# A change to a kernel

A Trainium2 kernel in raw Bass. Each change is traced through the code before it is run; then its result is given, and at the end why.

## The inputs

From the reference program:

~~~python
D_MODEL = 2048
BATCH = 1
SEQ = 256
DEPTH = 1
N_META = 16
D_FF = 5632
FFN_RES = 0.5
EPS = 1e-6
DSA_HEADS = 8
DSA_HEAD_DIM = 128
DSA_WIDTH = DSA_HEADS * DSA_HEAD_DIM
IDX_HEADS = 16
IDX_DIM = 64
TOPK_MAX = 256
Q_BLOCK = 128
GLA_HEADS = 4
GLA_DK = 128
GLA_DV = 256
GLA_KEY_WIDTH = GLA_HEADS * GLA_DK
GLA_WIDTH = GLA_HEADS * GLA_DV
GLA_GATE_RANK = 16
GLA_TAU = 16.0
GLA_CHUNK = 64
MIX_WIDTH = DSA_WIDTH + GLA_WIDTH
IN_SPLITS = (DSA_WIDTH, DSA_WIDTH, DSA_WIDTH,
             IDX_HEADS * IDX_DIM, IDX_DIM, IDX_HEADS,
             GLA_KEY_WIDTH, GLA_KEY_WIDTH, GLA_WIDTH,
             GLA_GATE_RANK, GLA_WIDTH)
IN_WIDTH = sum(IN_SPLITS)
CHUNK = 64
D_RWKV = D_MODEL // 2
D_HGRN = D_MODEL - D_RWKV
RWKV_HEAD = 64
RWKV_HEADS = D_RWKV // RWKV_HEAD
DECAY_RANK = max(32, int(round(1.8 * D_RWKV ** 0.5 / 32)) * 32)
A_RANK = max(32, int(round(1.8 * D_RWKV ** 0.5 / 32)) * 32)
VRES_RANK = max(32, int(round(1.3 * D_RWKV ** 0.5 / 32)) * 32)
def setup_inputs(seed=0):
    out = dict(first_inputs(seed))
    for name, value in second_inputs(seed + 1).items():
        if name != "x":
            out[name + "_2"] = value
    return out
def setup_inputs(seed=0):
    import zlib
    import numpy as np
    out = dict(_drawn_inputs(seed))
    spreads = {}
    factors = {'b_gate': 8.0,
     'gla_norm_g': 3.945,
     'mix_post_g': 3.616,
     'ffn2_pre_g': 5.612,
     'ffn2_post_g': 8.0,
     'w_decay_up_2': 8.0,
     'a0_2': 6.233,
     'k_k_2': 200.0,
     'k_a_2': 5.042,
     'ln_x_w_2': 54.256,
     'ln_x_b_2': 200.0,
     'g_norm_w_2': 40.088,
     'ln_b_2': 2.809}
    for name, (base, spread) in spreads.items():
        noise = np.random.default_rng([zlib.crc32(name.encode()), seed]).standard_normal(out[name].shape)
        drawn = base * np.exp(spread * noise) if base else spread * noise
        out[name] = __import__('jax').numpy.asarray(drawn.astype(out[name].dtype))
    for name, factor in factors.items():
        out[name] = (out[name] * factor).astype(out[name].dtype)
    return out
~~~

## The kernel

This version passes the check below. Parts that the changes do not touch are left out, as marked.

~~~python
from contextlib import ExitStack
import concourse.bass as bass
from concourse import mybir
import numpy as np
ALU = mybir.AluOpType
ACT = mybir.ActivationFunctionType
AX = mybir.AxisListType
F32 = mybir.dt.float32
F32R = mybir.dt.float32r
U8 = mybir.dt.uint8
P = 128
D = 2048
DC = D // P
N_META = 16
SEQ = 256
T1 = N_META + SEQ
D_FF = 5632
FT = D_FF // P
# ... lines 19 to 21 left out
IDX_HEADS = 16
# ... lines 23 to 33 left out
        self.sem = ctx.enter_context(nc.semaphore(name))
        self.n = 0
    def on(self, instruction, by=1):
        instruction.then_inc(self.sem, by)
        self.n += by
        return instruction
class Machine:
    def __init__(self, nc, ctx):
        self.nc, self.ctx = nc, ctx
        self.signals = {}
        self.unit = 0
        self.group = 0
        self.pairs = 0
        self.squares = 0
    def sb(self, name, shape, dt=F32, ctx=None, side="left"):
        return (ctx or self.ctx).enter_context(self.nc.sbuf_tensor(name, shape, dt, side=side))
    def sig(self, name):
        if name not in self.signals:
            self.signals[name] = Signal(self.nc, self.ctx, name)
        return self.signals[name]
    def open_x(self, name):
        self.x_scope = self.ctx.enter_context(ExitStack())
        self.x_hi, self.x_lo = (self.sb(f"{name}_{part}", [P, DC, T1], F32R, self.x_scope, "right") for part in ("hi", "lo"))
# ... lines 57 to 61 left out
    def block(self):
        return self.nc.Block(no_gpsimd_drain=True)
# ... lines 64 to 73 left out
        self.base = {s: s.n for s in (self.summed, self.scaled, self.rooted)}
# ... lines 75 to 84 left out
        cleared = self.m.sig("acc_cleared")
# ... lines 86 to 113 left out
        self.m, self.h, self.T, self.gain, self.update, self.norm = m, h, T, gain, update, norm
        self.scaled, self.added = m.sig("update_scaled"), m.sig("residual_added")
        self.high, self.low = m.sig("x_high"), m.sig("x_low")
        self.base = {s: s.n for s in (self.scaled, self.added, self.high, self.low)}
    def dve(self, dve, middle):
        base = self.base
# ... lines 120 to 198 left out
        bank, start, stop = stage.bank(u)
# ... lines 200 to 220 left out
    first = 1 if feed is not None else 0
    last = max(count // 4 - 1, first)
# ... lines 223 to 235 left out
        def _(sp):
            over(sp, lambda i, u: ring.load(sp, i, u))
# ... lines 238 to 293 left out
    per_group, pairs, chunks = 1, 0, DC
# ... lines 295 to 304 left out
    def bank(self, u):
        return 0, True, True
    def tile(self, i, u):
        return self.out[:, bass.ds(4 * i + u, 1), 0:self.T].rearrange("p a t -> p (a t)")
# ... lines 309 to 344 left out
    per_group, pairs, norm, norm_rstd = 2, FT // 2, None, None
# ... lines 346 to 352 left out
        first = self.half * (FT // 2) * P
# ... lines 354 to 356 left out
    def bank(self, u):
        return u % 2, True, True
# ... lines 359 to 367 left out
        group, pair = self.g0 + u // 2, self.p0 + u // 2
# ... lines 369 to 392 left out
class Down:
    per_group, pairs = 2, 0
# ... lines 395 to 402 left out
        first = (self.half * 2 + u % 2) * self.chunks * P
# ... lines 404 to 408 left out
    def bank(self, u):
        return 0, u % 2 == 0, u % 2 == 1
    def tile(self, i, u):
        return self.y[:, bass.ds(2 * i + u // 2, 1), 0:self.T].rearrange("p a t -> p (a t)")
    def evacuate_act(self, act, i, u):
        m, group = self.m, self.g0 + u // 2
        if u % 2 == 1 and self.half == 0:
            act.wait_ge(m.units_done, self.n0 + 4 * i + u + 1 + SPLIT)
            act.activation(self.tile(i, u), m.dense_bank(group, 0)[:, 0:self.T], ACT.Copy).then_inc(m.banks_free, 1)
    def evacuate_dve(self, dve, i, u):
        m, group = self.m, self.g0 + u // 2
        if u % 2 == 1 and self.half == 1:
            dve.wait_ge(m.units_done, self.n0 + 4 * i + u + 1 + SPLIT)
            dve.tensor_tensor(self.tile(i, u), m.dense_bank(group, 0)[:, 0:self.T], self.tile(i, u),
                              ALU.add).then_inc(m.banks_free, 1)
# ... lines 424 to 430 left out
FREE_BANKS = [0, 1, 4, 5, 2, 6]
OUT_BANKS = [4, 5, 2, 6, 0, 1]
LEVELS = [64, 32, 16, 8, 4, 2, 1]
def make_masks(m, pool):
    made, full = m.sig("masks_made"), m.masks_full
    made.on(pool.memset(full[:, :, :], 0.0))
    pool.wait_ge(made.sem, made.n)
    for level, h in enumerate(LEVELS):
        view = full[:, level, :].rearrange("p (n a h) -> p n a h", a=2, h=h)[:, :, 1, :]
        made.on(pool.memset(view, 1.0))
        blocks = P // (2 * h)
        for base, sign in ((0, 1), (h - 1, -1)):
# ... lines 443 to 450 left out
def to_tokens(m, source, chunks, tiles, tokens, name):
    turned = m.sig("chunks_turned")
    bank = FREE_BANKS
    copied = [m.sig("turned_copied_act"), m.sig("turned_copied_dve")]
    groups = [(j, c) for j in range(len(tiles)) for c in range(0, chunks, 4)]
    turned0, copied0 = turned.n, [c.n for c in copied]
    with m.block() as block:
        @block.tensor
        def _(pe):
            for g, (j, c0) in enumerate(groups):
                t0, n = tiles[j]
                if g >= 4:
                    pe.wait_ge(copied[g % 2].sem, copied0[g % 2] + (g - 4) // 2 + 1)
# ... lines 464 to 467 left out
        def copy(eng, parity):
            for g, (j, c0) in enumerate(groups):
                if g % 2 == parity:
                    n = tiles[j][1]
                    dst, src = tokens[0:n, j, c0 * P:(c0 + 4) * P], m.ps[0:n, bank[g % 4], :]
                    eng.wait_ge(turned.sem, turned0 + g + 1)
# ... lines 474 to 476 left out
        def _(act):
            copy(act, 0)
        @block.vector
        def _(dve):
            copy(dve, 1)
def index_scores(m, proj, scores, scope):
# ... lines 483 to 485 left out
    keys, turned, scaled = m.sig("idx_keys_copied"), m.sig("idx_weights_turned"), m.sig("idx_weights_scaled")
    made, relued, added = m.sig("idx_logits_made"), m.sig("idx_relued"), m.sig("idx_added")
    masked = m.sig("idx_masked")
    with m.block() as block:
        @block.scalar
        def _(act):
            keys.on(act.activation(ik2[0:IDX_DIM, :], proj[0:IDX_DIM, 32, :], ACT.Copy))
            keys.on(act.activation(ik2[IDX_DIM:P, :], proj[0:IDX_DIM, 32, :], ACT.Copy))
        @block.tensor
        def _(pe):
            w = proj[IDX_DIM:IDX_DIM + IDX_HEADS, 32, :]
            for j, (t0, n) in enumerate(QUERIES):
                mm = pe.matmul(m.ps[0:n, 2, j * 32:j * 32 + IDX_HEADS], w[:, t0:t0 + n],
                               m.ident[IDX_DIM:IDX_DIM + IDX_HEADS, IDX_DIM:IDX_DIM + IDX_HEADS],
                               start=True, stop=True)
            turned.on(mm)
        @block.vector
        def _(dve):
            dve.wait_ge(turned.sem, turned.n)
            for j, (t0, n) in enumerate(QUERIES):
                scaled.on(dve.tensor_scalar(weights[0:n, j, :], m.ps[0:n, 2, j * 32:j * 32 + IDX_HEADS],
                                            float(IDX_HEADS) ** -0.5, None, ALU.mult))
    order = [(j, h) for j in range(len(QUERIES)) for h in range(IDX_HEADS)]
    made0, relued0, added0 = made.n, relued.n, added.n
    with m.block() as block:
        @block.tensor
        def _(pe):
            for x, (j, h) in enumerate(order):
                (t0, n), half = QUERIES[j], (h % 2) * IDX_DIM
                if x >= 4:
                    pe.wait_ge(relued.sem, relued0 + x - 3)
                made.on(pe.matmul(m.ps[0:n, FREE_BANKS[x % 4], 0:t0 + n], proj[half:half + IDX_DIM, 24 + h // 2, t0:t0 + n],
                                  ik2[half:half + IDX_DIM, 0:t0 + n], start=True, stop=True))
# ... lines 519 to 539 left out
        def _(pool):
            for j, (t0, n) in enumerate(QUERIES):
                acc = scores[0:n, j, 0:t0 + n]
                pool.wait_ge(added.sem, added0 + (j + 1) * IDX_HEADS)
                masked.on(pool.affine_select(out=acc, in_=acc, compare_op=ALU.is_ge, fill=MASKED, base=t0,
                                             pattern=[[-1, t0 + n]], channel_multiplier=1))
            pool.wait_ge(masked.sem, masked.n)
# ... lines 547 to 572 left out
def attend(m, proj, v_tokens, bias, o, scope):
    H = DSA_HEADS
# ... lines 575 to 578 left out
    made, biased, peaked = m.sig("attn_products"), m.sig("attn_biased"), m.sig("attn_peaks")
    exped, inverted, normed = m.sig("attn_exps"), m.sig("attn_inverted"), m.sig("attn_normed")
    turned, copied, out_made, out_copied = (m.sig("attn_turned"), m.sig("attn_turned_copied"),
                                            m.sig("attn_outputs"), m.sig("attn_outputs_copied"))
    for j, (t0, n) in enumerate(QUERIES):
# ... lines 584 to 586 left out
        base = {s: s.n for s in (made, biased, peaked, exped, inverted, normed, turned, copied, out_made,
                                 out_copied)}
        groups = [(half, i) for half in range(2) for i in range(len(keys))]
        with m.block() as block:
            @block.tensor
            def _(pe):
# ... lines 593 to 597 left out
                for g, (half, i) in enumerate(groups):
                    s0, sn = keys[i]
                    if g >= 2:
                        pe.wait_ge(copied.sem, base[copied] + g - 1)
# ... lines 602 to 606 left out
                for half in range(2):
                    pe.wait_ge(copied.sem, base[copied] + (half + 1) * len(keys))
# ... lines 609 to 639 left out
            def _(act):
# ... lines 641 to 644 left out
                for g, (half, i) in enumerate(groups):
                    sn = keys[i][1]
                    act.wait_ge(turned.sem, base[turned] + g + 1)
# ... lines 648 to 650 left out
def decay_attention(m, name, q, k, b, T, v_tokens, v0, dv_chunks, out, out0):
    H = 4
# ... lines 653 to 657 left out
    cleared = m.sig("decay_cleared")
    with ExitStack() as scope:
# ... lines 660 to 664 left out
        base = {s: s.n for s in (diff_q, diff_k, exped, q_made, k_made, paired, chosen)}
# ... lines 666 to 672 left out
        with m.block() as block:
# ... lines 674 to 692 left out
            def _(dve):
# ... lines 694 to 699 left out
                def choose(level):
                    n = T if level == L else span(level)[0]
                    dve.wait_ge(paired.sem, base[paired] + level + 1)
                    if level == 0:
                        dve.wait_ge(cleared.sem, cleared.n + 2)
# ... lines 705 to 751 left out
            def _(act):
                for level in range(L):
                    n = span(level)[0]
                    act.wait_ge(diff_q.sem, base[diff_q] + level + 1)
                    act.wait_ge(diff_k.sem, base[diff_k] + level + 1)
                    exped.on(act.activation(e[:, level % 2, :, 0:n], e[:, level % 2, :, 0:n], ACT.Exp))
# ... lines 758 to 764 left out
        base = {s: s.n for s in (exped, q_made, k_made, paired, chosen)}
        with m.block() as block:
# ... lines 767 to 799 left out
            def _(pe):
# ... lines 801 to 812 left out
                for g in range(len(tiles) * dv_chunks):
                    j, c = g // dv_chunks, g % dv_chunks
                    tn = tiles[j][1]
                    for h in range(H):
                        for i in range(j + 1):
# ... lines 818 to 823 left out
                            mm = pe.matmul(m.ps[:, OUT_BANKS[g], h * tn:(h + 1) * tn], v_tokens[0:sn, i, col:col + P],
                                           pairs, start=i == 0, stop=i == j)
                    paired.on(mm)
def gla(m, dram, proj, gates, v_tokens, scope):
    H = GLA_HEADS
    b = m.sb("gla_log_decay", [P, H, T1], ctx=scope)
    steps, made, logs = m.sig("gla_steps"), m.sig("gla_gate_logits"), m.sig("gla_logs")
    base = {s: s.n for s in (steps, made, logs)}
# ... lines 832 to 838 left out
            def _(sp):
                loaded.on(sp.dma_start(up[:, :], dram["w_gate_up"][0]), 16)
            @block.tensor
            def _(pe):
                pe.wait_ge(loaded.sem, 16)
                for h in range(H):
                    made.on(pe.matmul(m.ps[:, h, 0:T1], up[:, h * P:(h + 1) * P], proj[0:16, 16, :],
                                      start=True, stop=True))
# ... lines 847 to 861 left out
            def _(act):
                act.wait_ge(steps.sem, base[steps] + 5)
                logs.on(act.activation(size[:, :, :], size[:, :, :], ACT.Exp, scale=-1.0))
                act.wait_ge(logs.sem, base[logs] + 1)
                logs.on(act.activation(size[:, :, :], size[:, :, :], ACT.Ln, bias=1.0))
# ... lines 867 to 869 left out
        for t0, n in tiles:
            steps.on(dve.tensor_tensor_scan(b[:, h, t0:t0 + n], m.ones[:, 0:n], b[:, h, t0:t0 + n], 0.0,
                                            ALU.mult, ALU.add))
def norm_heads(m, name, o, per_head, eps, gain, gates):
    squared, summed, scaled = m.sig("head_squares"), m.sig("head_sums"), m.sig("head_norm_steps")
    rooted, gated = m.sig("head_roots"), m.sig("head_gates")
    base = {s: s.n for s in (squared, summed, scaled, rooted, gated)}
    chunks, T = o.shape[1], o.shape[2]
    heads = chunks // per_head
    cols = gain.shape[1]
    with ExitStack() as scope:
        sq = m.sb(f"{name}_head_squares", [P, chunks, T], ctx=scope)
        inv = m.sb(f"{name}_head_rstd", [P, heads, T], ctx=scope)
        with m.block() as block:
            @block.scalar
            def _(act):
                for h in range(heads):
                    part = slice(h * per_head, (h + 1) * per_head)
# ... lines 888 to 894 left out
            def _(pe):
                for h in range(heads):
                    pe.wait_ge(squared.sem, base[squared] + h + 1)
                    for c in range(per_head):
                        mm = pe.matmul(m.ps[:, h, 0:T], m.ones[:, :], sq[:, h * per_head + c, :], start=c == 0,
                                       stop=c == per_head - 1)
                    summed.on(mm)
# ... lines 902 to 916 left out
            def _(pool):
                for c in range(0, chunks, 2):
                    pair = c // (2 * per_head)
# ... lines 920 to 925 left out
D_RWKV = D // 2
PAIRS = D_RWKV // P
HEAD = 64
CHUNK = 64
# ... lines 930 to 936 left out
STEPS = [level for level in reversed(range(len(LEVELS))) if 2 * LEVELS[level] <= CHUNK]
def lane(e):
    return slice(e * HEAD, (e + 1) * HEAD)
class Masks64:
    def __init__(self, m, scope):
        n = len(STEPS)
        self.all = m.sb("masks64", [P, n + 3, CHUNK], ctx=scope)
        self.heads = m.sb("same_head", [P, P], ctx=scope)
        made, filled = m.sig("masks64_made"), m.sig("same_head_made")
        with m.block() as block:
            @block.vector
            def _(dve):
                for x, level in enumerate(STEPS + [None, None, len(LEVELS)]):
                    if level is None:
                        continue
                    for e in range(2):
                        made.on(dve.tensor_copy(self.all[lane(e), x, :], m.masks[lane(e), level, lane(e)]))
# ... lines 954 to 967 left out
        self.strict, self.causal, self.equal = n, n + 1, n + 2
    def wide(self, x):
        return self.all[:, x:x + 1, :].broadcast_to([P, PAIRS, CHUNK])
# ... lines 971 to 982 left out
    made, gated, steps = m.sig("lora_made"), m.sig("rwkv_gates"), m.sig("rwkv_steps")
# ... lines 984 to 988 left out
        base = {s: s.n for s in (made, gated, steps, summed, act_steps)}
        with m.block() as block:
            @block.sync
            def _(sp):
                loaded.on(sp.dma_start(up[lane(0), :], dram["w_decay_up_2"][0]), 16)
                loaded.on(sp.dma_start(up[lane(1), :], dram["a_up_2"][0]), 16)
            @block.scalar
            def _(act):
                tanhed.on(act.activation(proj[lane(0), 32, :], proj[lane(0), 32, :], ACT.Tanh))
                for x in range(2 * PAIRS):
                    c, dst, bias = x // 2, (sums, beta)[x % 2], (col["w_decay0"], col["a0"])[x % 2]
                    act.wait_ge(made.sem, base[made] + x + 1)
                    gated.on(act.activation(dst[:, c, :], m.ps[:, x % 4, 0:SEQ], ACT.Sigmoid, bias=bias[:, c:c + 1]))
# ... lines 1002 to 1012 left out
            def _(dve):
                steps.on(dve.tensor_tensor(alpha[:, :, :], k, wide_column(col["k_k"]), ALU.mult))
                dve.wait_ge(steps.sem, base[steps] + 1)
                steps.on(dve.tensor_tensor(tmp[:, :, :], alpha[:, :, :], alpha[:, :, :], ALU.mult))
                steps.on(dve.tensor_scalar(small[:, :], col["k_a"], -1.0, 1.0, ALU.mult, ALU.add))
        base = {s: s.n for s in (steps, summed, act_steps)}
        with m.block() as block:
            @block.tensor
            def _(pe):
                head_sums(pe, m, masks.heads[:, :], tmp, 0, summed)
                pe.wait_ge(steps.sem, base[steps] + 5)
                head_sums(pe, m, masks.heads[:, :], bonus, 4, summed)
            @block.scalar
            def _(act):
                act.wait_ge(summed.sem, base[summed] + 4)
                act_steps.on(act.activation(halves(tmp[:, :, :]), sums_view(m, 0), ACT.Sqrt))
# ... lines 1029 to 1043 left out
def rwkv_decays(m, proj, sums, alpha, beta, bonus, tmp, last):
    steps, act_steps = m.sig("rwkv_steps"), m.sig("rwkv_act_steps")
    r, k, v = proj[:, 0:PAIRS, :], proj[:, PAIRS:2 * PAIRS, :], proj[:, 2 * PAIRS:3 * PAIRS, :]
    base = {s: s.n for s in (steps, act_steps)}
    with m.block() as block:
        @block.vector
        def _(dve):
# ... lines 1051 to 1064 left out
            steps.on(dve.tensor_tensor(k, k, tmp[:, :, :], ALU.mult))
            steps.on(dve.tensor_tensor(beta[:, :, :], beta[:, :, :], tmp[:, :, :], ALU.mult))
            m.marks = (exclusive, used_alpha, used_r)
        @block.scalar
        def _(act):
            exclusive, used_alpha, used_r = m.marks
            act.wait_ge(steps.sem, exclusive)
            act_steps.on(act.activation(tmp[:, :, :], tmp[:, :, :], ACT.Exp, scale=-DECAY))
            act.wait_ge(steps.sem, used_alpha)
            act_steps.on(act.activation(tmp[:, :, :], sums[:, :, :], ACT.Exp, scale=-DECAY))
            act_steps.on(act.activation(last[:, :, :], sums.rearrange("p a (c t) -> p a c t", t=CHUNK)[:, :, :, CHUNK - 1],
                                        ACT.Exp, scale=-DECAY))
# ... lines 1077 to 1095 stand in the diff
        for pair in range(PAIRS):
            for e in range(2):
# ... lines 1098 to 1255 stand in the diff
    base = {s: s.n for s in (summed, steps, act_steps)}
    with ExitStack() as scope:
        sq = m.sb("gn_squares", [P, PAIRS, SEQ], ctx=scope)
        with m.block() as block:
            @block.tensor
            def _(pe):
                head_sums(pe, m, masks.heads[:, :], o, 0, summed)
                pe.wait_ge(act_steps.sem, base[act_steps] + 2)
                head_sums(pe, m, masks.heads[:, :], sq, 4, summed)
            @block.scalar
            def _(act):
                act_steps.on(act.activation(z, z, ACT.Silu))
                act.wait_ge(steps.sem, base[steps] + 1)
                act_steps.on(act.activation(sq[:, :, :], o, ACT.Square))
                act.wait_ge(steps.sem, base[steps] + 2)
                act_steps.on(act.activation(sq[:, :, :], sq[:, :, :], ACT.Sqrt))
# ... lines 1272 to 1293 left out
    steps, act_steps = m.sig("hgrn_steps"), m.sig("hgrn_act_steps")
# ... lines 1295 to 1359 left out
def layer_norm_out(m, y, out):
    w, b = column(m, "ln_w_2"), column(m, "ln_b_2")
    added, squared, summed = m.sig("ln_added"), m.sig("ln_squared"), m.sig("ln_sums")
    steps, rooted, normed, biased = m.sig("ln_steps"), m.sig("ln_rooted"), m.sig("ln_normed"), m.sig("ln_biased")
    turned, copied, stored = m.sig("out_turned"), m.sig("out_copied"), m.sig("stored")
    centred = m.sig("ln_centred")
    T = SEQ
    with ExitStack() as scope:
# ... lines 1368 to 1370 left out
        with m.block() as block:
# ... lines 1372 to 1401 left out
            def _(pe):
                for c in range(DC):
                    pe.wait_ge(added.sem, c + 1)
                    mm = pe.matmul(m.ps[:, 6, 0:T], m.ones[:, :], y[:, c, :], start=c == 0, stop=c == DC - 1)
                summed.on(mm)
                for c in range(DC):
                    if c % 4 == 0:
                        pe.wait_ge(squared.sem, c // 4 + 1)
                    mm = pe.matmul(m.ps[:, 7, 0:T], m.ones[:, :], sq[:, c, :], start=c == 0, stop=c == DC - 1)
                summed.on(mm)
        rows = sq[:, :, :].rearrange("p (j a) t -> p j (a t)", j=2)
        with m.block() as block:
            @block.tensor
            def _(pe):
                for g in range(8):
                    j, c0 = g % 2, 4 * (g // 2)
                    for c in range(4):
                        mm = pe.transpose(m.ps[:, g, c * P:(c + 1) * P], y[:, c0 + c, j * P:(j + 1) * P],
                                          m.ident[:, :])
                    turned.on(mm)
            @block.vector
            def _(dve):
                for g in range(8):
                    j, c0 = g % 2, 4 * (g // 2)
                    dve.wait_ge(turned.sem, g + 1)
                    copied.on(dve.tensor_copy(rows[:, j, c0 * P:(c0 + 4) * P], m.ps[:, g, :]))
            @block.sync
            def _(sp):
                for g in range(8):
                    j, c0 = g % 2, 4 * (g // 2)
                    sp.wait_ge(copied.sem, g + 1)
                    stored.on(sp.dma_start(out[0, j * P:(j + 1) * P, c0 * P:(c0 + 4) * P],
                                           rows[:, j, c0 * P:(c0 + 4) * P]), 16)
                sp.wait_ge(stored.sem, stored.n)
# ... lines 1436 to 1442 left out
def set_up(m, dram, first):
    made, loaded = m.sig("constants_made"), m.sig("tokens_loaded")
    params_loaded, turned, copied = m.sig("params_loaded"), m.sig("tokens_turned"), m.sig("turned_copied")
    halved = m.sig("gains_halved")
    loaded0 = loaded.n
    with ExitStack() as scope:
# ... lines 1449 to 1489 left out
        with m.block() as block:
            @block.tensor
            def _(pe):
                pe.wait_ge(params_loaded.sem, params_loaded.n)
                for j in range(3):
                    mm = pe.transpose(m.ps[:, 7, j * P:(j + 1) * P], rows[:, j, :], m.ident[:, :])
                turned.on(mm)
                pe.wait_ge(loaded.sem, ready)
                for c in range(DC):
                    if c >= 4:
                        pe.wait_ge(copied.sem, copied0 + c - 4 + 2)
                    for j, (t0, n) in enumerate(TILES):
                        mm = pe.transpose(m.ps[:, c % 4, t0:t0 + n], tokens[0:n, j, c * P:(c + 1) * P],
# ... lines 1503 to 1505 left out
            def _(dve):
                dve.wait_ge(turned.sem, turned0 + 1)
                copied.on(dve.tensor_copy(m.columns[:, :, :].rearrange("p a b -> p (a b)"),
                                          m.ps[:, 7, 0:3 * P]))
                dve.wait_ge(copied.sem, copied0 + 1)
                for x, name in enumerate(("ffn1_post_g", "ffn2_post_g")):
                    halved.on(dve.tensor_scalar(m.half_gain[:, x, :], column(m, name), 0.5, None, ALU.mult))
                for c in range(DC):
                    dve.wait_ge(turned.sem, turned0 + c + 2)
# ... lines 1515 to 1518 left out
def build(nc, dram, out):
    with ExitStack() as ctx:
        m = Machine(nc, ctx)
        m.param = {}
        m.ps = ctx.enter_context(nc.psum_tensor("ps", [P, 8, 512], F32))
# ... lines 1524 to 1528 left out
        m.ident = m.sb("ident", [P, P])
# ... lines 1530 to 1535 left out
        m.masks = m.sb("masks", [P, len(LEVELS) + 1, P], U8)
# ... lines 1537 to 1547 left out
        stored = m.sig("stored")
# ... lines 1549 to 1602 left out
        with ExitStack() as scope:
            proj = m.sb("rwkv_proj", [P, 33, SEQ], ctx=scope)
            feed = make_feed(m, h, SEQ, None, (y, m.half_gain[:, 1, :], m.rstd_post))
            with ExitStack() as inner:
                differences = m.sb("shift_differences", [P, 2, SEQ], ctx=inner)
                dense(m, rwkv_stage(proj, differences), hgrn_stage(None), feed)
            y_scope.close()
            o_dsa_scope.close()
            m.close_x()
            masks = Masks64(m, scope)
            alpha, beta, bonus = (m.sb(f"rwkv_{x}", [P, PAIRS, SEQ], ctx=scope) for x in ("alpha", "beta", "bonus"))
            last = m.sb("rwkv_last_decay", [P, PAIRS, SEQ // CHUNK], ctx=scope)
            with ExitStack() as inner:
                sums, tmp = (m.sb(f"rwkv_{x}", [P, PAIRS, SEQ], ctx=inner) for x in ("sums", "tmp"))
                rwkv_vectors(m, dram, proj, masks, sums, alpha, beta, bonus, tmp)
# ... lines 1618 to 1628 stand in the diff
        with ExitStack() as scope:
            proj = m.sb("hgrn_proj", [P, 32, SEQ], ctx=scope)
            dense(m, hgrn_stage(proj), out_stage(None, w_out_2), make_feed(m, h, SEQ))
            with ExitStack() as inner:
                b = m.sb("hgrn_log_decay", [P, 8, SEQ], ctx=inner)
                m.close_x()
                hgrn_gates(m, proj, b[:, :, :], inner)
                tokens = m.sb("hgrn_tokens", [P, 2, D // 2], ctx=inner)
                to_tokens(m, proj[:, 16:24, :], 8, TILES[0:2], tokens, "hgrn")
                for g in range(2):
                    heads = slice(4 * g, 4 * g + 4)
                    decay_attention(m, f"hgrn{g}", proj[:, heads, :], proj[:, 8 + 4 * g:12 + 4 * g, :], b[:, heads, :],
# ... lines 1641 to 1649 left out
def ffn_stages(m, dram, name, T, y, scope, declare=True):
    def buffer(part, shape, dt=F32):
# ... lines 1652 to 1680 left out
~~~

## The check

Each version is built for the chip and then run in the instruction-level simulator with its race detector on. The run must end, and the outputs must be finite and agree with the reference within bounds. A version can fail by a data race, a semaphore race, a deadlock, NaN or inf, wrong values, a read of memory that it has not written, or a refusal by the build. The simulator fills memory that was never written with NaN and refuses most reads of bytes that still belong to an earlier tile. The race detector takes semaphore waits and drains, with what follows from them, as order. Queue order serves between TensorE's matmuls and transposes, except in the row-tile case below; on another engine it does not order a compute instruction's write after an earlier compute instruction's read, whatever the distance. It also counts as data races, when nothing orders them, two engines on one PSUM bank and 32-partition quadrant, reads included; two matmuls from different row tiles of one tiling mode into one bank and quadrant; and two Pool instructions in which different Q7 cores both read or both write the same 16 partitions, the cores being counted from each operand's start partition. A wait on an engine's compute instruction covers its earlier compute instructions. Most reads of SBUF or PSUM bytes last written under another tensor's name are refused, padding included.

## Change 1, to the kernel above

~~~diff
--- before.py
+++ after.py
@@ -1077,19 +1077,25 @@
             act.wait_ge(steps.sem, used_r)
             act_steps.on(act.activation(tmp[:, :, :], sums[:, :, :], ACT.Exp, scale=DECAY))
 class Rwkv:
+    CHUNKS = SEQ // CHUNK
+    LEVEL_COUNT = len(STEPS)
+    MASKED_JOBS, PLAIN_JOBS = 4, 3
+    SCAN_STEPS = 4
+    Y_BANK, X_BANK, XT_BANK, RHS_BANK, SA_BANK, STATE_BANK, JOB_BANK = range(7)
+    OUT_BANK = RHS_BANK
     def __init__(self, m, scope, proj, last, alpha, beta, masks, out):
         self.m, self.masks, self.last, self.out = m, masks, last, out
         self.r, self.k, self.v = (proj[:, a * PAIRS:(a + 1) * PAIRS, :] for a in range(3))
         self.alpha, self.beta = alpha, beta
-        def tile(name, n=2):
-            return m.sb(f"rwkv_{name}", [P, n, PAIRS, CHUNK], ctx=scope)
+        def tile(name, n=2, width=CHUNK):
+            return m.sb(f"rwkv_{name}", [P, n, PAIRS, width], ctx=scope)
         self.tok = {name: tile(f"{name}_tokens") for name in ("beta", "k", "v")}
         self.lb, self.lk, self.mb, self.mk = (tile(x) for x in ("lb", "lk", "mb", "mk"))
-        self.level, self.x, self.xt, self.y = (tile(x) for x in ("level", "x", "xt", "y"))
+        self.xt_block = tile("xt_block", 2, P)
+        self.level_block, self.y_block = (tile(x, 1, P)[:, 0] for x in ("level_block", "y_block"))
+        self.x, self.xt, self.y = (tile(x, 1)[:, 0] for x in ("x", "xt", "y"))
         self.rhs, self.sa, self.state = (tile(x, 1)[:, 0] for x in ("rhs", "sa", "state"))
         self.fresh = self.rhs
-    def flat(self, x):
-        return x.rearrange("p a b -> p (a b)")
     def bank(self, b):
         return self.m.ps[:, b, :].rearrange("p (a b) -> p a b", b=CHUNK)
     def heads(self, pe, bank, terms, signal):
@@ -1098,158 +1104,207 @@
                 for x, (lhs, rhs) in enumerate(terms):
                     mm = pe.matmul(self.bank(bank)[lane(e), pair, :], lhs(e, pair), rhs(e, pair), start=x == 0,
                                    stop=x == len(terms) - 1)
-        return signal.on(mm)
-    def prepare(self, first):
-        m, masks = self.m, self.masks
-        made, kept = m.sig("rwkv_products"), m.sig("rwkv_kept")
-        copied = m.sig("rwkv_turned")
-        ident = m.ident
+        signal.on(mm)
+    def pairs(self, pe, bank, blocks, rhs, signal):
+        for pair in range(PAIRS):
+            mm = pe.matmul(self.bank(bank)[:, pair, :], blocks[:, pair, :], rhs(pair), start=True, stop=True)
+        signal.on(mm)
+    def jobs(self, c):
+        unit, masks, b = self.m.ident, self.masks, c % 2
+        def part(x):
+            return lambda e, p: x[lane(e), p, c * CHUNK:(c + 1) * CHUNK]
+        def turned(e, p):
+            return unit[lane(e), lane(e)]
+        return [(part(self.beta), part(self.alpha), self.lb[:, b], masks.strict),
+                (part(self.beta), turned, self.tok["beta"][:, b], None),
+                (part(self.k), part(self.alpha), self.lk[:, b], masks.strict),
+                (part(self.k), turned, self.tok["k"][:, b], None),
+                (part(self.beta), part(self.r), self.mb[:, b], masks.causal),
+                (part(self.v), turned, self.tok["v"][:, b], None),
+                (part(self.k), part(self.r), self.mk[:, b], masks.causal)]
+    def pauses(self, i):
+        steps = [("scan", i - 1, g) for g in range(self.SCAN_STEPS)] if i >= 1 else []
+        if i + 1 < self.CHUNKS:
+            steps += [("job", i + 1, x) for x in range(self.MASKED_JOBS + self.PLAIN_JOBS)]
+        return steps
+    def run(self):
+        m, masks, CHUNKS, LEVEL_COUNT = self.m, self.masks, self.CHUNKS, self.LEVEL_COUNT
+        MASKED_JOBS, PLAIN_JOBS, JOBS = self.MASKED_JOBS, self.PLAIN_JOBS, self.MASKED_JOBS + self.PLAIN_JOBS
+        last = LEVEL_COUNT - 1
+        cleared, levelled = m.sig("rwkv_cleared"), m.sig("inverse_levels")
+        y_made, y_kept, y_split = m.sig("inverse_y_made"), m.sig("inverse_y_kept"), m.sig("inverse_y_split")
+        x_grown, xt_grown = m.sig("inverse_x_grown"), m.sig("inverse_xt_grown")
+        x_kept, xt_kept, xt_split = m.sig("inverse_x_kept"), m.sig("inverse_xt_kept"), m.sig("inverse_xt_split")
+        job_made, job_kept, job_copied = m.sig("rwkv_products"), m.sig("rwkv_kept"), m.sig("rwkv_turned")
+        made, kept = m.sig("scan_products"), m.sig("scan_kept")
+        advanced, stored = m.sig("scan_states"), m.sig("scan_outputs")
+        CLEARS = 5
+        def alone(x):
+            return lambda e, p: x[lane(e), p, :]
         def part(x, c):
-            t0 = (first + c) * CHUNK
-            return lambda e, p: x[lane(e), p, t0:t0 + CHUNK]
-        def held(x, c):
-            return lambda e, p: x[lane(e), c, p, :]
-        def unit(e, p):
-            return ident[lane(e), lane(e)]
-        jobs = []
-        for c in range(2):
-            jobs += [((part(self.beta, c), part(self.alpha, c)), self.lb[:, c], masks.strict),
-                     ((part(self.k, c), part(self.alpha, c)), self.lk[:, c], masks.strict),
-                     ((part(self.beta, c), part(self.r, c)), self.mb[:, c], masks.causal),
-                     ((part(self.k, c), part(self.r, c)), self.mk[:, c], masks.causal),
-                     ((part(self.beta, c), unit), self.tok["beta"][:, c], None),
-                     ((part(self.k, c), unit), self.tok["k"][:, c], None),
-                     ((part(self.v, c), unit), self.tok["v"][:, c], None)]
-        masked = [x for x, job in enumerate(jobs) if job[2] is not None]
-        plain = [x for x, job in enumerate(jobs) if job[2] is None]
-        base = {s: s.n for s in (made, kept, copied)}
-        with m.block() as block:
-            @block.tensor
-            def _(pe):
-                for x, (term, _, mask) in enumerate(jobs):
-                    if x >= 8:
-                        if jobs[x - 8][2] is not None:
-                            pe.wait_ge(kept.sem, base[kept] + masked.index(x - 8) + 1)
-                        else:
-                            pe.wait_ge(copied.sem, base[copied] + plain.index(x - 8) + 1)
-                    self.heads(pe, x % 8, [term], made)
-            @block.vector
-            def _(dve):
-                for x in masked:
-                    dve.wait_ge(made.sem, base[made] + x + 1)
-                    kept.on(dve.tensor_tensor(jobs[x][1], self.bank(x % 8), masks.wide(jobs[x][2]), ALU.mult))
-            @block.scalar
-            def _(act):
-                for x in plain:
-                    act.wait_ge(made.sem, base[made] + x + 1)
-                    copied.on(act.activation(jobs[x][1], self.bank(x % 8), ACT.Copy))
-        levelled, y_made, y_kept = m.sig("inverse_levels"), m.sig("inverse_y_made"), m.sig("inverse_y_kept")
-        grown, x_kept = m.sig("inverse_grown"), m.sig("inverse_kept")
-        base = {s: s.n for s in (levelled, y_made, y_kept, grown, x_kept)}
-        last = len(STEPS) - 1
+            return lambda e, p: x[lane(e), p, c * CHUNK:(c + 1) * CHUNK]
         with m.block() as block:
             @block.gpsimd
             def _(pool):
-                for s in range(len(STEPS)):
-                    for c in range(2):
-                        if s >= 1:
-                            pool.wait_ge(y_made.sem, base[y_made] + 2 * (s - 1) + c + 1)
+                for x in (self.level_block, self.xt_block[:, 0], self.y_block, self.xt_block[:, 1], self.state):
+                    cleared.on(pool.memset(x, 0.0))
+                pool.wait_ge(cleared.sem, CLEARS)
+                for i in range(CHUNKS):
+                    pool.wait_ge(job_kept.sem, MASKED_JOBS * i + 1)
+                    for s in range(LEVEL_COUNT):
+                        if i or s:
+                            pool.wait_ge(y_made.sem, LEVEL_COUNT * i + s)
                         if s == 1:
-                            pool.wait_ge(x_kept.sem, base[x_kept] + 2 * c + 2)
-                        levelled.on(pool.tensor_tensor(self.level[:, c], self.lb[:, c], masks.wide(s), ALU.mult))
+                            pool.wait_ge(xt_kept.sem, (LEVEL_COUNT + 1) * i + 2)
+                        for e in range(2):
+                            levelled.on(pool.tensor_tensor(self.level_block[lane(e), :, lane(e)],
+                                                           self.lb[lane(e), i % 2],
+                                                           masks.wide(s)[lane(e)], ALU.mult))
                 pool.wait_ge(levelled.sem, levelled.n)
             @block.tensor
             def _(pe):
-                for s in range(len(STEPS)):
-                    for c in range(2):
-                        pe.wait_ge(levelled.sem, base[levelled] + 2 * s + c + 1)
-                        rhs = unit if s == 0 else held(self.x, c)
-                        if s >= 1:
-                            pe.wait_ge(x_kept.sem, base[x_kept] + 4 * (s - 1) + 2 * c + 2)
-                        self.heads(pe, c, [(held(self.level, c), rhs)], y_made)
-                    if s == 0:
-                        continue
-                    for c in range(2):
-                        pe.wait_ge(y_kept.sem, base[y_kept] + 2 * (s - 1) + c + 1)
+                def job(c, x):
+                    left, right, _, _ = self.jobs(c)[x]
+                    if x % 2 == 0 and MASKED_JOBS * c + x // 2 > 0:
+                        pe.wait_ge(job_kept.sem, MASKED_JOBS * c + x // 2)
+                    if x % 2 == 1 and PLAIN_JOBS * c + x // 2 > 0:
+                        pe.wait_ge(job_copied.sem, PLAIN_JOBS * c + x // 2)
+                    self.heads(pe, self.JOB_BANK + x % 2, [(left, right)], job_made)
+                def scan(c, g):
+                    def held(x):
+                        return lambda e, p: x[lane(e), c % 2, p, :]
+                    if g == 0:
+                        pe.wait_ge(job_kept.sem, MASKED_JOBS * (c + 1))
+                        pe.wait_ge(job_copied.sem, PLAIN_JOBS * (c + 1))
+                        pe.wait_ge(cleared.sem, CLEARS)
+                        if c:
+                            pe.wait_ge(advanced.sem, 2 * c)
+                            pe.wait_ge(stored.sem, c)
+                        self.heads(pe, self.RHS_BANK, [(part(self.alpha, c), alone(self.state)),
+                                                       (held(self.lk), held(self.tok["v"]))], made)
+                    if g == 1:
+                        pe.wait_ge(kept.sem, 2 * c + 1)
+                        pe.wait_ge(xt_split.sem, 2 * LEVEL_COUNT * (c + 1))
+                        self.pairs(pe, self.SA_BANK, self.xt_block[:, c % 2], lambda p: self.rhs[:, p, :], made)
+                    if g == 2:
+                        pe.wait_ge(kept.sem, 2 * c + 2)
+                        self.heads(pe, self.STATE_BANK, [(held(self.tok["beta"]), alone(self.sa)),
+                                                         (held(self.tok["k"]), held(self.tok["v"]))], made)
+                    if g == 3:
+                        self.heads(pe, self.OUT_BANK, [(alone(self.state), part(self.r, c)),
+                                                       (alone(self.sa), held(self.mb)),
+                                                       (held(self.tok["v"]), held(self.mk))], made)
+                def pause(i, n):
+                    for kind, c, x in self.pauses(i)[n:n + 1]:
+                        (scan if kind == "scan" else job)(c, x)
+                for x in range(JOBS):
+                    job(0, x)
+                for i in range(CHUNKS):
+                    for s in range(LEVEL_COUNT):
+                        pe.wait_ge(levelled.sem, 2 * (LEVEL_COUNT * i + s + 1))
+                        if s == 0:
+                            self.pairs(pe, self.Y_BANK, self.level_block, lambda p: masks.all[:, masks.equal, :],
+                                       y_made)
+                            pause(i, 0)
+                            continue
+                        pe.wait_ge(x_kept.sem, last * i + s)
+                        self.pairs(pe, self.Y_BANK, self.level_block, lambda p: self.x[:, p, :], y_made)
+                        pause(i, 2 * s - 1)
                         if s < last:
-                            self.heads(pe, 2 + 2 * c, [(held(self.xt, c), held(self.y, c))], grown)
-                        self.heads(pe, 3 + 2 * c, [(held(self.y, c), held(self.xt, c))], grown)
+                            pe.wait_ge(y_kept.sem, last * i + s)
+                            pe.wait_ge(xt_split.sem, 2 * (LEVEL_COUNT * i + s))
+                            self.pairs(pe, self.X_BANK, self.xt_block[:, i % 2], lambda p: self.y[:, p, :], x_grown)
+                        pe.wait_ge(y_split.sem, 2 * (last * i + s))
+                        pe.wait_ge(xt_kept.sem, (LEVEL_COUNT + 1) * i + s + 1)
+                        self.pairs(pe, self.XT_BANK, self.y_block, lambda p: self.xt[:, p, :], xt_grown)
+                        pause(i, 2 * s)
+                for n in range(self.SCAN_STEPS):
+                    pause(CHUNKS, n)
             @block.scalar
             def _(act):
-                for s in range(1, len(STEPS)):
-                    for c in range(2):
-                        act.wait_ge(y_made.sem, base[y_made] + 2 * s + c + 1)
-                        y_kept.on(act.activation(self.y[:, c], self.bank(c), ACT.Copy))
+                def job(c, x):
+                    if x % 2 == 1:
+                        act.wait_ge(job_made.sem, JOBS * c + x + 1)
+                        job_copied.on(act.activation(self.jobs(c)[x][2], self.bank(self.JOB_BANK + 1), ACT.Copy))
+                def scan(c, g):
+                    if g == 0:
+                        act.wait_ge(made.sem, 4 * c + 1)
+                        kept.on(act.activation(self.rhs, self.bank(self.RHS_BANK), ACT.Copy))
+                    if g == 1:
+                        act.wait_ge(made.sem, 4 * c + 2)
+                        kept.on(act.activation(self.sa, self.bank(self.SA_BANK), ACT.Copy))
+                    if g == 3:
+                        act.wait_ge(made.sem, 4 * c + 4)
+                        stored.on(act.activation(self.out[:, :, c * CHUNK:(c + 1) * CHUNK], self.bank(self.OUT_BANK),
+                                                 ACT.Copy))
+                def pause(i, n):
+                    for kind, c, x in self.pauses(i)[n:n + 1]:
+                        (scan if kind == "scan" else job)(c, x)
+                def split(i, s):
+                    act.wait_ge(xt_kept.sem, (LEVEL_COUNT + 1) * i + s + 2)
+                    for e in range(2):
+                        xt_split.on(act.activation(self.xt_block[lane(e), i % 2, :, lane(e)], self.xt[lane(e)],
+                                                   ACT.Copy))
+                act.wait_ge(cleared.sem, CLEARS)
+                for x in range(JOBS):
+                    job(0, x)
+                for i in range(CHUNKS):
+                    for s in range(LEVEL_COUNT):
+                        if s >= 1:
+                            act.wait_ge(y_made.sem, LEVEL_COUNT * i + s + 1)
+                            y_kept.on(act.activation(self.y, self.bank(self.Y_BANK), ACT.Copy))
+                            pause(i, 2 * s - 1)
+                        split(i, s)
+                        pause(i, 2 * s)
+                for n in range(self.SCAN_STEPS):
+                    pause(CHUNKS, n)
             @block.vector
             def _(dve):
-                for c in range(2):
-                    dve.wait_ge(y_made.sem, base[y_made] + c + 1)
-                    x_kept.on(dve.tensor_tensor(self.x[:, c], self.bank(c), masks.wide(masks.equal), ALU.add))
-                    x_kept.on(dve.tensor_tensor(self.xt[:, c], self.level[:, c], masks.wide(masks.equal), ALU.add))
-                n = base[grown]
-                for s in range(1, len(STEPS)):
-                    for c in range(2):
-                        n += 1 if s == last else 2
-                        dve.wait_ge(grown.sem, n)
+                def job(c, x):
+                    if x % 2 == 0:
+                        _, _, out, mask = self.jobs(c)[x]
+                        dve.wait_ge(job_made.sem, JOBS * c + x + 1)
+                        job_kept.on(dve.tensor_tensor(out, self.bank(self.JOB_BANK), masks.wide(mask), ALU.mult))
+                def scan(c, g):
+                    if g == 2:
+                        dve.wait_ge(made.sem, 4 * c + 3)
+                        advanced.on(dve.tensor_tensor(self.fresh, self.bank(self.STATE_BANK), self.state, ALU.add))
+                    if g == 3:
+                        dve.wait_ge(advanced.sem, 2 * c + 1)
+                        dve.wait_ge(made.sem, 4 * c + 4)
+                        decay = self.last[:, :, c:c + 1].broadcast_to([P, PAIRS, CHUNK])
+                        advanced.on(dve.tensor_tensor(self.state, self.fresh, decay, ALU.mult))
+                def pause(i, n):
+                    for kind, c, x in self.pauses(i)[n:n + 1]:
+                        (scan if kind == "scan" else job)(c, x)
+                def first_level(i):
+                    dve.wait_ge(y_made.sem, LEVEL_COUNT * i + 1)
+                    x_kept.on(dve.tensor_tensor(self.x, self.bank(self.Y_BANK), masks.wide(masks.equal), ALU.add))
+                    if i:
+                        dve.wait_ge(xt_split.sem, 2 * LEVEL_COUNT * i)
+                    for e in range(2):
+                        xt_kept.on(dve.tensor_tensor(self.xt[lane(e)], self.level_block[lane(e), :, lane(e)],
+                                                     masks.wide(masks.equal)[lane(e)], ALU.add))
+                dve.wait_ge(cleared.sem, CLEARS)
+                for x in range(JOBS):
+                    job(0, x)
+                for i in range(CHUNKS):
+                    first_level(i)
+                    pause(i, 0)
+                    for s in range(1, LEVEL_COUNT):
+                        dve.wait_ge(y_made.sem, LEVEL_COUNT * i + s + 1)
+                        for e in range(2):
+                            y_split.on(dve.tensor_copy(self.y_block[lane(e), :, lane(e)],
+                                                       self.bank(self.Y_BANK)[lane(e)]))
+                        pause(i, 2 * s - 1)
                         if s < last:
-                            x_kept.on(dve.tensor_tensor(self.x[:, c], self.bank(2 + 2 * c), self.x[:, c], ALU.add))
-                        else:
-                            x_kept.on(dve.engine_nop())
-                        x_kept.on(dve.tensor_tensor(self.xt[:, c], self.bank(3 + 2 * c), self.xt[:, c], ALU.add))
-    def scan(self, first):
-        m = self.m
-        made, kept, advanced = m.sig("scan_products"), m.sig("scan_kept"), m.sig("scan_states")
-        stored = m.sig("scan_outputs")
-        base = {s: s.n for s in (made, kept, advanced, stored)}
-        def held(x, c):
-            return lambda e, p: x[lane(e), c, p, :]
-        def alone(x):
-            return lambda e, p: x[lane(e), p, :]
-        def part(x, c):
-            t0 = (first + c) * CHUNK
-            return lambda e, p: x[lane(e), p, t0:t0 + CHUNK]
-        with m.block() as block:
-            @block.tensor
-            def _(pe):
-                for c in range(2):
-                    if c:
-                        pe.wait_ge(advanced.sem, base[advanced] + 2 * c)
-                    self.heads(pe, 0, [(part(self.alpha, c), alone(self.state)),
-                                       (held(self.lk, c), held(self.tok["v"], c))], made)
-                    pe.wait_ge(kept.sem, base[kept] + 2 * c + 1)
-                    self.heads(pe, 1, [(held(self.xt, c), alone(self.rhs))], made)
-                    pe.wait_ge(kept.sem, base[kept] + 2 * c + 2)
-                    self.heads(pe, 2, [(held(self.tok["beta"], c), alone(self.sa)),
-                                       (held(self.tok["k"], c), held(self.tok["v"], c))], made)
-                    self.heads(pe, 3 + c, [(alone(self.state), part(self.r, c)),
-                                           (alone(self.sa), held(self.mb, c)),
-                                           (held(self.tok["v"], c), held(self.mk, c))], made)
-            @block.scalar
-            def _(act):
-                for c in range(2):
-                    act.wait_ge(made.sem, base[made] + 4 * c + 1)
-                    kept.on(act.activation(self.rhs, self.bank(0), ACT.Copy))
-                    act.wait_ge(made.sem, base[made] + 4 * c + 2)
-                    kept.on(act.activation(self.sa, self.bank(1), ACT.Copy))
-                    act.wait_ge(made.sem, base[made] + 4 * c + 4)
-                    t0 = (first + c) * CHUNK
-                    stored.on(act.activation(self.out[:, :, t0:t0 + CHUNK], self.bank(3 + c), ACT.Copy))
-            @block.vector
-            def _(dve):
-                for c in range(2):
-                    dve.wait_ge(made.sem, base[made] + 4 * c + 3)
-                    advanced.on(dve.tensor_tensor(self.fresh, self.bank(2), self.state, ALU.add))
-                    dve.wait_ge(advanced.sem, base[advanced] + 2 * c + 1)
-                    dve.wait_ge(made.sem, base[made] + 4 * c + 4)
-                    decay = self.last[:, :, first + c:first + c + 1].broadcast_to([P, PAIRS, CHUNK])
-                    advanced.on(dve.tensor_tensor(self.state, self.fresh, decay, ALU.mult))
-    def start(self):
-        m = self.m
-        cleared = m.sig("state_cleared")
-        with m.block() as block:
-            @block.vector
-            def _(dve):
-                cleared.on(dve.memset(self.state, 0.0))
+                            dve.wait_ge(x_grown.sem, (last - 1) * i + s)
+                            x_kept.on(dve.tensor_tensor(self.x, self.bank(self.X_BANK), self.x, ALU.add))
+                        dve.wait_ge(xt_grown.sem, last * i + s)
+                        xt_kept.on(dve.tensor_tensor(self.xt, self.bank(self.XT_BANK), self.xt, ALU.add))
+                        pause(i, 2 * s)
+                for n in range(self.SCAN_STEPS):
+                    pause(CHUNKS, n)
 def rwkv_finish(m, masks, o, bonus, z, out):
     gn_w, gn_b = column(m, "ln_x_w_2"), column(m, "ln_x_b_2")
     summed, steps, act_steps = m.sig("rwkv_head_sums"), m.sig("rwkv_steps"), m.sig("rwkv_act_steps")
@@ -1618,11 +1673,7 @@
                 rwkv_decays(m, proj, sums, alpha, beta, bonus, tmp, last)
             with ExitStack() as inner:
                 o = proj[:, 2 * PAIRS:3 * PAIRS, :]
-                scan = Rwkv(m, inner, proj, last, alpha, beta, masks, o)
-                scan.start()
-                for first in range(0, SEQ // CHUNK, 2):
-                    scan.prepare(first)
-                    scan.scan(first)
+                Rwkv(m, inner, proj, last, alpha, beta, masks, o).run()
             o_rwkv = m.sb("o_rwkv", [P, PAIRS, SEQ], side="right")
             rwkv_finish(m, masks, o, bonus, proj[:, 3 * PAIRS:4 * PAIRS, :], o_rwkv[:, :, :])
         m.open_x("x_again")
~~~

### Trace

1. Hunks in order.
   - Constants: four chunks, level count `len(STEPS)`, jobs 4 + 3, PSUM banks 0 to 7 named, with `OUT_BANK = RHS_BANK`.
   - Tiles: `xt_block` [P,2,8,128]; `level_block` and `y_block` [P,8,128]; `x`, `xt`, `y` single [P,8,64].
   - New helpers `pairs` (128-row matmuls), `jobs` and `pauses`.
   - `prepare`, `scan` and `start` are replaced by one block, `run`, with Pool, PE, ACT and DVE streams and semaphores counted from zero.
   - The driver calls `Rwkv(...).run()` once.

2. Sizes. `STEPS` keeps the levels with 2h <= 64, so h = 1, 2, 4, 8, 16, 32: `LEVEL_COUNT` is 6 and `last` is 5. Old tiles: 11 x 4096 + 3 x 2048 = 51200 bytes per partition. New tiles: 7 x 4096 + 8192 + 2 x 4096 + 6 x 2048 = 57344. Growth is 6 KiB, against a scope that held 16 KiB of `sums` and `tmp` just before; the total cannot be formed. A bank view is 8 x 64 fp32 = 2 KiB, exactly one bank.

3. Can the pause lists overrun? Each iteration has indices 0 to 10, eleven places. For i = 0 there are 7 jobs (0 to 6); for i = 1 and 2, 4 scan steps and 7 jobs; for i = 3, 4 scan steps; after the loop, the 4 steps of scan 3. All work fits, and the three engines visit the places in the same order.

4. Is every block read after a write under its own name? Pool memsets `level_block`, both halves of `xt_block`, `y_block` and `state`, five increments of `cleared`. Pool, ACT and DVE each wait for 5, and PE scan g = 0 does too. The off-diagonal zeros are never overwritten, since writers use `[lane(e), :, lane(e)]`. Pool's half-partition writes start at partition 64 for e = 1, so other cores than in the memset write there, but `pool.wait_ge(cleared.sem, CLEARS)` stands between. Closed.

5. Is any operand illegal? Pool touches only SBUF. DVE `tensor_tensor` has at most one PSUM input. `level_block[lane(e)]` and `masks.wide(...)[lane(e)]` start at the same partition. `pairs` uses K = 128, M = 128, N = 64 with one start and stop per column slice. Nothing is refused here.

6. Counts for the inverse. Per chunk: `levelled` 12, `y_made` 6, `x_kept` 1 + 4 = 5, `xt_kept` 2 + 5 = 7, `y_split` 10, `y_kept` 5, `xt_split` 12, `x_grown` 4, `xt_grown` 5. At i = 0, s = 1: PE waits `levelled` 4 and `x_kept` 1, then `y_kept` 1 and `xt_split` 2, then `y_split` 2 and `xt_kept` 2. At i = 2, s = 3: `x_kept` 13, `y_kept` 13, `xt_split` 30. At i = 3, s = 5: `xt_kept` 27, `y_split` 40. Each agrees with its producers, and no producer waits on the result it feeds, so no cycle shows.

7. Who reads bank 0 after `y_made`? At i = 0, s = 1 ACT runs `act.wait_ge(y_made.sem, LEVEL_COUNT * i + s + 1)`, which is 2, then `y_kept.on(act.activation(self.y, self.bank(self.Y_BANK), ACT.Copy))`. DVE runs `dve.wait_ge(y_made.sem, LEVEL_COUNT * i + s + 1)`, also 2, then `dve.tensor_copy(self.y_block[lane(e), :, lane(e)], self.bank(self.Y_BANK)[lane(e)])` twice.
   ACT covers all 128 partitions of bank 0; the DVE copies cover 0 to 63 and 64 to 127. Is one ordered behind the other?

8. ACT's route to its copy. After `cleared` 5 and the seven jobs come `split(0, 0)`, which waits `xt_kept` 2, then the pause-0 entry, job (1, 0), even and so nothing on ACT, then `y_made` 2. No wait concerns `y_split`.
   DVE's route: jobs, `first_level(0)` with `y_made` 1, pause 0 with job (1, 0) waiting `job_made` 8, then `y_made` 2. No wait concerns `y_kept`. Both copies depend only on the same PE matmul, and the meeting points come after them: PE waits `y_kept` 1 and `y_split` 2 later. Nothing orders the pair. The Trainium skill's PSUM page states that ScalarE and VectorE reading one bank and quadrant at once raises a collision, read against read included, and the check counts that as a data race. The removed code had only ACT read that bank at s >= 1, and at s = 0 only DVE.

9. Does a later level differ? At s = 5, i = 0, the same pair waits `y_made` 6 on both engines with nothing between. The pattern recurs in each of the 20 levels s = 1 to 5 over four chunks.

10. Is bank 0 safe against the next write? For s < 5, PE's wait on `y_kept` precedes the next `pairs` into bank 0. At s = 5 that wait is under `if s < last`, so it is skipped. PE then waits `y_split` 10 and `xt_kept` 6, passes an empty pause (i = 0 has no entries 9 and 10), and at i = 1 waits `levelled` 14. Pool reached 14 through `job_kept` 5 and `y_made` 6; DVE and PE supply those, not ACT. So PE's write at i = 1, s = 0 is unordered with ACT's read at (0, 5). This is a second race.

11. Is `xt` safe at s = 5? ACT's `split(0, 4)` reads `self.xt` after `xt_kept` 6. DVE rewrites `self.xt` after `xt_grown` 5; PE skipped the wait on `xt_split` 10 there, also under `if s < last`. No chain from ACT reaches DVE: a third unordered pair, on SBUF.

12. The other double buffers. `job(i + 1)` writes parity (i + 1) % 2 after scan (i - 1) has issued on PE, and writers wait for `job_made` of later matmuls, which complete in program order. `lb` is freed through `y_made`, after `levelled`. `OUT_BANK` sharing bank 3 with the right-hand side is guarded by `kept` before g = 3 and by `stored` c at the next g = 0. `fresh` over `rhs` follows the PE read through `made` 4c + 3. These close.

13. Forecast. No refusal, deadlock or unwritten read shows earlier. The ACT and DVE reads of bank 0 in step 7 have no ordering on any schedule and arise in the first chunk's second level, ahead of the other two races. A data race is the expected first failure.

Verdict before the run: it fails with a data race (chance of passing: 4 in 100).

### Result

The version failed with a data race.

~~~text
PsumBankConflict: PSUM bank conflict (core 0): Activation READ(ps) and the earlier DVE READ(ps) both use PSUM bank 0, partitions 0-31, and nothing orders them: the earlier instruction is DVE instruction #1233 and engine Activation is only synchronized with DVE instructions through #1231.
Prior Instruction I-14182 : DVE TensorCopy wait:S[inverse_y_made]>=2 out=[dt.float32@rwkv_y_block_set:[[1024, 64], [128, 8], [1, 64]]] in=[dt.float32@ps_set:[[4096, 64], [1, 512]]]  update:S[inverse_y_split]++1
Current Instruction I-14014 : ACT Activation wait:S[inverse_y_made]>=2 out=[dt.float32@rwkv_y_set:[[512, 128], [1, 512]]] in=[dt.float32@ps_set:[[4096, 128], [1, 512]], 0, 1, 0] func=ActivationFunctionType.Copy  update:S[inverse_y_kept]++1
~~~

## Trying a fix

Step 7 found this fault. The ACT copy into `rwkv_y` and DVE #1233 into `rwkv_y_block` both read bank 0 behind `inverse_y_made` 2. A DVE wait on `y_kept` orders them; placed there, it also supplies the order missing in steps 10 and 11.

~~~diff
--- before.py
+++ after.py
@@ -1294,4 +1294,5 @@
                     for s in range(1, LEVEL_COUNT):
                         dve.wait_ge(y_made.sem, LEVEL_COUNT * i + s + 1)
+                        dve.wait_ge(y_kept.sem, last * i + s)
                         for e in range(2):
                             y_split.on(dve.tensor_copy(self.y_block[lane(e), :, lane(e)],
~~~

ACT makes five `y_kept` increments per chunk, so `last * i + s` names the copy of the same level. PE's `y_split` wait then covers that copy at s = 5, and the copy covers `split(i, 4)` before `xt` is rewritten. ACT's copy needs only `y_made` and earlier places, so no cycle appears. No space is added. The remaining risk is a hidden race or wrong values elsewhere in the merged streams. Chance of passing: 89 in 100.

The patched version passed the check.

The run confirms that the added DVE wait removes the reported conflict and that no further fault shows in the check; the patched version was not run on a chip. The wait cures the fault at all 20 levels and takes back no line of the change. It gives up the overlap of the two bank 0 reads, and it also holds the DVE copies behind what ACT issued before its own copy. A wait in ACT instead would leave the pair of step 11 unordered. No run isolated the cure of steps 10 and 11.

## Why change 1 failed

The deciding rule is the check's: two engines on one PSUM bank and quadrant conflict, reads included, unless semaphore waits or drains, with what follows from them, order the two. Before the change a single engine read the bank at each level, so no order between readers of one level was needed.

A chip would be harmed if the reads overlapped, which one shared trigger makes likely. The Trainium skill's PSUM page measured ScalarE read against VectorE read on one bank and quadrant: the collision error is raised and readers mostly get wrong data. This kernel on a chip: not run.

The trace in hindsight. Steps 7 and 8 decided it. Step 1 is false in "PSUM banks 0 to 7 named": `range(7)` names 0 to 6, and bank 7 is reached only as `self.JOB_BANK + 1`. The counts in steps 2, 3, 6 and 9 recount correctly.

Steps 10 and 11 name further unordered pairs that the code supports but the message does not show. The patched version has neither: at i = 0, s = 5 DVE waits for `y_kept` 5. That covers ACT's bank 0 read before `y_split` 10 lets PE go on, and ACT's earlier `split(0, 4)` before `xt` is rewritten. The pass also supports steps 2 to 6 and 12, for the check only.

To carry over. When a change makes two engines read the same bank and quadrant of PSUM after the same matmul, look for a wait, or a chain of waits, that puts one reader after the other; waits by the matmul engine on both of them afterwards order neither against the other. When a wait sits under `if s < last`, also trace what the last level then leaves unordered.
